# A change to a kernel

A Trainium2 kernel in Tile for eight cores. Each change is traced through the code before it is run; then its result is given, and at the end why.

## The reference

~~~python
import math
import jax, jax.numpy as jnp
from jax import lax
import numpy as np
D_MODEL = 1024
BATCH = 1
SEQ = 1024
DEPTH = 1
DEC_BATCH = 1
DEC_SEQ = 1024
PAST_LEN = 128
MIX_W = D_MODEL
POOL_W = MIX_W // 2
N_POOL = 4
POOL_GROUP = POOL_W // N_POOL
POOL_WINDOWS = (2, 4, 8, 16)
HEAD_DIM = 64
N_HEADS = (MIX_W - POOL_W) // HEAD_DIM
N_KV = 2
GROUP = N_HEADS // N_KV
Q_W = N_HEADS * HEAD_DIM
KV_W = N_KV * HEAD_DIM
IN_W = POOL_W + Q_W + 2 * KV_W
AX_DIM = HEAD_DIM // 2
ROPE_THETA = 10000.0
GRID_W = 64
Q_BLOCK = 128
D_FF = ((8 * D_MODEL // 3 + 255) // 256) * 256
PLE_DIM = 256
EPS = 1e-6
kernel_name = "hybrid_pool_gqa_axial_encoder"
def rms_norm(x, g):
    xf = x.astype(jnp.float32)
    y = xf * lax.rsqrt(jnp.mean(xf * xf, axis=-1, keepdims=True) + EPS)
    return (y * g.astype(jnp.float32)).astype(x.dtype)
def axial_rope_tables(seq):
    rows = seq // GRID_W
    row = jnp.repeat(jnp.arange(rows, dtype=jnp.float32), GRID_W)
    col = jnp.tile(jnp.arange(GRID_W, dtype=jnp.float32), rows)
    inv = 1.0 / (ROPE_THETA ** (jnp.arange(0, AX_DIM, 2, dtype=jnp.float32) / AX_DIM))
    ang = jnp.concatenate([row[:, None] * inv, col[:, None] * inv], axis=-1)
    return jnp.cos(ang), jnp.sin(ang)
def apply_rope(x, cos, sin):
    xf = x.astype(jnp.float32).reshape(*x.shape[:-1], HEAD_DIM // 2, 2)
    x0, x1 = xf[..., 0], xf[..., 1]
    c = cos[None, :, None, :]
    s = sin[None, :, None, :]
    out = jnp.stack([x0 * c - x1 * s, x0 * s + x1 * c], axis=-1)
    return out.reshape(x.shape).astype(x.dtype)
def pool_mixer(u, pool_w, pool_scale):
    B, S, _ = u.shape
    uf = u.astype(jnp.float32).reshape(B, S, N_POOL, POOL_GROUP)
    cs = jnp.concatenate([jnp.zeros((B, 1, N_POOL, POOL_GROUP), jnp.float32),
                          jnp.cumsum(uf, axis=1)], axis=1)
    t = jnp.arange(S)
    outs = []
    for g, w in enumerate(POOL_WINDOWS):
        lo = jnp.clip(t - w // 2, 0, S - 1)
        hi = jnp.clip(t + (w - 1 - w // 2), 0, S - 1)
        win = cs[:, hi + 1, g] - cs[:, lo, g]
        cnt = (hi - lo + 1).astype(jnp.float32)[None, :, None]
        outs.append(win / cnt - uf[:, :, g])
    m = jnp.stack(outs, axis=2).astype(u.dtype)
    y = jnp.einsum('bsgc,gcd->bsgd', m, pool_w)
    return y.reshape(B, S, POOL_W) * pool_scale
def block_attention(q, k, v):
    B, S, _, _ = q.shape
    nblk = S // Q_BLOCK
    scale = 1.0 / math.sqrt(HEAD_DIM)
    qb = q.reshape(B, nblk, Q_BLOCK, N_KV, GROUP, HEAD_DIM).transpose(1, 0, 2, 3, 4, 5)
    def one_block(qblk):
        s = jnp.einsum('bqkgd,bskd->bkgqs', qblk, k, preferred_element_type=jnp.float32) * scale
        p = jax.nn.softmax(s, axis=-1).astype(v.dtype)
        return jnp.einsum('bkgqs,bskd->bqkgd', p, v)
    o = lax.map(one_block, qb)
    return o.transpose(1, 0, 2, 3, 4, 5).reshape(B, S, Q_W)
def encoder_layer(x, p, ln_mix_pre, ln_mix_post, w_in, pool_w, pool_scale, q_norm, k_norm, w_out,
                  ln_ffn_pre, ln_ffn_post, w_gate, w_up, w_down, w_ple_proj, w_ple_gate, b_ple_gate):
    B, S, _ = x.shape
    cos, sin = axial_rope_tables(S)
    h = rms_norm(x, ln_mix_pre)
    z = h @ w_in
    u = z[..., :POOL_W]
    q = z[..., POOL_W:POOL_W + Q_W].reshape(B, S, N_HEADS, HEAD_DIM)
    k = z[..., POOL_W + Q_W:POOL_W + Q_W + KV_W].reshape(B, S, N_KV, HEAD_DIM)
    v = z[..., POOL_W + Q_W + KV_W:].reshape(B, S, N_KV, HEAD_DIM)
    pool_out = pool_mixer(u, pool_w, pool_scale)
    q = apply_rope(rms_norm(q, q_norm), cos, sin)
    k = apply_rope(rms_norm(k, k_norm), cos, sin)
    attn_out = block_attention(q, k, v)
    mix = jnp.concatenate([pool_out, attn_out], axis=-1) @ w_out
    x = x + rms_norm(mix, ln_mix_post)
    h = rms_norm(x, ln_ffn_pre)
    f = (jax.nn.silu(h @ w_gate) * (h @ w_up)) @ w_down
    x = x + rms_norm(f, ln_ffn_post)
    e = p @ w_ple_proj
    g = jax.nn.sigmoid((x @ w_ple_gate + b_ple_gate).astype(jnp.float32)).astype(x.dtype)
    return x + e * g
def setup_float32(seed: int = 0) -> dict:
    key = jax.random.key(0)
    ks = jax.random.split(key, 24)
    f32 = jnp.float32
    def nrm(k, shape, scale):
        return jax.random.normal(k, shape, f32) * scale
    def gain(k, shape):
        return 1.0 + 0.05 * jax.random.normal(k, shape, f32)
    return {
        "x_prompt": nrm(ks[0], (BATCH, SEQ, D_MODEL), 1.0),
        "x_sample": nrm(ks[1], (DEC_BATCH, DEC_SEQ, D_MODEL), 1.0),
        "p_prompt": nrm(ks[2], (DEPTH, BATCH, SEQ, PLE_DIM), 1.0),
        "p_sample": nrm(ks[3], (DEPTH, DEC_BATCH, DEC_SEQ, PLE_DIM), 1.0),
        "ln_mix_pre": gain(ks[4], (DEPTH, D_MODEL)),
        "ln_mix_post": gain(ks[5], (DEPTH, D_MODEL)),
        "w_in": nrm(ks[6], (DEPTH, D_MODEL, IN_W), D_MODEL ** -0.5),
        "pool_w": nrm(ks[7], (DEPTH, N_POOL, POOL_GROUP, POOL_GROUP), POOL_GROUP ** -0.5),
        "pool_scale": gain(ks[8], (DEPTH, POOL_W)),
        "q_norm": gain(ks[9], (DEPTH, HEAD_DIM)),
        "k_norm": gain(ks[10], (DEPTH, HEAD_DIM)),
        "w_out": nrm(ks[11], (DEPTH, MIX_W, D_MODEL), MIX_W ** -0.5),
        "ln_ffn_pre": gain(ks[12], (DEPTH, D_MODEL)),
        "ln_ffn_post": gain(ks[13], (DEPTH, D_MODEL)),
        "w_gate": nrm(ks[14], (DEPTH, D_MODEL, D_FF), D_MODEL ** -0.5),
        "w_up": nrm(ks[15], (DEPTH, D_MODEL, D_FF), D_MODEL ** -0.5),
        "w_down": nrm(ks[16], (DEPTH, D_FF, D_MODEL), D_FF ** -0.5),
        "w_ple_proj": nrm(ks[17], (DEPTH, PLE_DIM, D_MODEL), PLE_DIM ** -0.5),
        "w_ple_gate": nrm(ks[18], (DEPTH, D_MODEL, D_MODEL), D_MODEL ** -0.5),
        "b_ple_gate": nrm(ks[19], (DEPTH, D_MODEL), 0.02),
    }
def reference_float32(x_prompt, x_sample, p_prompt, p_sample, ln_mix_pre, ln_mix_post, w_in, pool_w, pool_scale,
              q_norm, k_norm, w_out, ln_ffn_pre, ln_ffn_post, w_gate, w_up, w_down,
              w_ple_proj, w_ple_gate, b_ple_gate):
    def trunk(x, p):
        for i in range(DEPTH):
            x = encoder_layer(x, p[i], ln_mix_pre[i], ln_mix_post[i], w_in[i], pool_w[i], pool_scale[i],
                              q_norm[i], k_norm[i], w_out[i], ln_ffn_pre[i], ln_ffn_post[i],
                              w_gate[i], w_up[i], w_down[i], w_ple_proj[i], w_ple_gate[i], b_ple_gate[i])
        return x
    y_prompt = trunk(x_prompt, p_prompt)
    y_sample = trunk(x_sample, p_sample)
    return (y_prompt, y_sample)
_drawn_inputs = setup_float32
def setup_float32(seed=0):
    import zlib
    import numpy as np
    out = dict(_drawn_inputs(seed))
    spreads = {}
    factors = {'q_norm': 8.0, 'k_norm': 8.0, 'b_ple_gate': 29.053}
    for name, (base, spread) in spreads.items():
        noise = np.random.default_rng([zlib.crc32(name.encode()), seed]).standard_normal(out[name].shape)
        drawn = base * np.exp(spread * noise) if base else spread * noise
        out[name] = __import__('jax').numpy.asarray(drawn.astype(out[name].dtype))
    for name, factor in factors.items():
        out[name] = (out[name] * factor).astype(out[name].dtype)
    return out
def setup_inputs():
    return {k: jnp.asarray(v).astype(jnp.bfloat16) for k, v in setup_float32(0).items()}
def reference(**inputs):
    out = reference_float32(**{k: v.astype(jnp.float32) for k, v in inputs.items()})
    return jax.tree.map(lambda v: v.astype(jnp.bfloat16), out)
~~~

## The kernel

This version passes the check below. Parts that the changes do not touch are left out, as marked.

~~~python
import contextlib
import types
import numpy as np
import concourse.bass as bass
import concourse.tile as tile
from concourse import mybir
from concourse.libnrt import PhysicalAddress, get_dma_mask_from_physical, logical_to_physical_core_id
from concourse.libnrt import TRN2_NUM_CORES_PER_NODE as NODE
BF = mybir.dt.bfloat16
F16 = mybir.dt.float16
F32 = mybir.dt.float32
ALU = mybir.AluOpType
ACT = mybir.ActivationFunctionType
AX = mybir.AxisListType
_SHARD = ("core_a", "core_b", "hbm")
EPS = 1e-6
WINDOWS = (2, 4, 8, 16)
MSCALE = 256.0
def input_shard_spec():
    return {
        "p_prompt": (None, None, _SHARD, None),
        "p_sample": (None, None, _SHARD, None),
    }
def _tables():
# ... lines 25 to 46 left out
    return rope, cnt.reshape(8, 512), mask.reshape(8, 32, 1)
def _route(logical, node_id_4):
    phys = [logical_to_physical_core_id(lg, node_id_4, trn_type="TRN2") for lg in (logical, logical - logical % 8)]
    return phys[1], get_dma_mask_from_physical(*phys)
def routes(arm):
    lg, node = arm.logical % NODE, arm.node_id_4
    first = lg - lg % 8
    total = sum(bin(_route(first + r, node)[1]).count("1") for r in range(1, 8))
    return (*_route(lg, node), total)
SAME_ARMS = [_route(lg, 0) for lg in range(NODE)] == [_route(lg, 1) for lg in range(NODE)]
def kernel(tc, ins, outs):
# ... lines 58 to 63 left out
    id16_d = nc.inline_tensor(np.eye(128, dtype=np.float16), name="ident_tab")
    xs = [ins["x_prompt"], ins["x_sample"]]
    ps = [ins["p_prompt"], ins["p_sample"]]
    w_in, w_out = ins["w_in"][0], ins["w_out"][0]
    w_gate, w_up, w_down = ins["w_gate"][0], ins["w_up"][0], ins["w_down"][0]
    w_pg, w_pp = ins["w_ple_gate"][0], ins["w_ple_proj"][0]
    ET = mybir.EngineType
    pid = nc.partition_id()
    with contextlib.ExitStack() as stack, (
        tc.sbuf_pool(name="wr", bufs=8)) as wr, (
        tc.sbuf_pool(name="cst", bufs=1)) as cst, (
        tc.sbuf_pool(name="act", bufs=1)) as act, (
        tc.sbuf_pool(name="tmp", bufs=2)) as tmp, (
        tc.psum_pool(name="ps", bufs=1)) as ps_pool, (
        tc.manual_schedule(engines={ET.PE, ET.SP, ET.Activation, ET.DVE, ET.Pool})):
        ph1 = stack.enter_context(contextlib.ExitStack())
        p1 = ph1.enter_context(tc.sbuf_pool(name="p1", bufs=1))
        def pbank(shape, dt=F32, tag="st", bufs=3):
            return ps_pool.tile(shape, dt, name="ps_" + tag, tag=tag, bufs=bufs)
        phS = stack.enter_context(contextlib.ExitStack())
        psS = phS.enter_context(tc.psum_pool(name="psS", bufs=1))
        def pbig(shape, dt=F32):
            return psS.tile(shape, dt, name="ps_s", tag="s", bufs=2)
        warm = cst.tile([128, 512], BF, name="warm")
        nc.vector.memset(warm[:], 0.0)
        wps = pbig([128, 2, 512])
        for i in range(9):
            nc.tensor.matmul(wps[:, 0, :], lhsT=warm[:, 0:128], rhs=warm[:], start=True, stop=True)
        nc.scalar.preload_act_table(ACT.Exp)
        x_sb = act.tile([128, 2, 1024], BF, name="x_sb")
        for t in range(2):
            nc.sync.dma_start(out=x_sb[:, t, :], in_=xs[t][0, bass.ds(pid * 128, 128), :])
        id16 = cst.tile([128, 128], F16, name="id16")
        nc.scalar.dma_start(out=id16[:], in_=id16_d[:, :])
        g8 = cst.tile([8, 2, 128], BF, name="g8")
        nc.scalar.dma_start(out=g8[:, 0, :], in_=ins["ln_mix_pre"][0].rearrange("(a b) -> a b", a=8))
        qkn = cst.tile([128, 2, 64], BF, name="qkn")
        nc.scalar.dma_start(out=qkn[:, 0, :], in_=ins["k_norm"][0].partition_broadcast(128))
        rope = cst.tile([128, 128], F32, name="rope")
        nc.scalar.dma_start(out=rope[:], in_=rope_d[bass.ds(pid * 128, 128), :])
        xh_sb = tmp.tile([128, 1024], BF, name="xh_sb", tag="h", bufs=2)[0:32, :]
        why = "pid is in range(8)"
        left = nc.s_assert_within((pid > 0) * (pid * 128 - 8), 0, 1016, skip_runtime_bounds_check_because=why)
        right = nc.s_assert_within((pid < 7) * (pid * 128 + 128), 0, 1016, skip_runtime_bounds_check_because=why)
        for t in range(2):
            nc.gpsimd.dma_start(out=xh_sb[t * 16:t * 16 + 8, :], in_=xs[t][0, bass.ds(left, 8), :])
            nc.gpsimd.dma_start(out=xh_sb[t * 16 + 8:t * 16 + 16, :], in_=xs[t][0, bass.ds(right, 8), :])
        hmask = cst.tile([32, 1], F32, name="hmask")
        nc.gpsimd.dma_start(out=hmask[:], in_=mask_d[bass.ds(pid * 32, 32), :])
        def wtile(src, ncols, pool=None, bufs=None):
            pool = pool or wr
            t_ = pool.tile([128, 4096], BF, name="wr", tag="wr")
            v = t_[:, 0:src.shape[1] * ncols].rearrange("p (a n) -> p a n", n=ncols)
            d = nc.sync.dma_start(out=v, in_=src)
            return v, d
        w_in_r = w_in.rearrange("(ko p) n -> p ko n", p=128)
        wkv, _ = wtile(w_in_r[:, :, 1024:1280], 256)
        kaug = p1.tile([65, 8, 2, 2, 128], F16, name="kaug")
        icnt = p1.tile([128, 4, 128], F16, name="icnt")
        nc.sync.dma_start(out=qkn[:, 1, :], in_=ins["q_norm"][0].partition_broadcast(128))
        wq = wr.tile([128, 4096], BF, name="wr", tag="wr").rearrange("p (a n) -> p a n", n=512)
        for hf in range(2):
            nc.sync.dma_start(out=wq[:, 4 * hf:4 * hf + 4, :], in_=w_in_r[:, 4 * hf:4 * hf + 4, 512:1024])
        nc.sync.dma_start(out=kaug[64:65].rearrange("o r g t k -> o (r g t k)"), in_=ones_d[:, :])
        nc.sync.dma_start(out=icnt[:].rearrange("p a b -> p (a b)"), in_=cnt_d[bass.ds(pid, 1), :].flatten().partition_broadcast(128))
        p_sb = p1.tile([128, 2, 256], BF, name="p_sb")
        for t in range(2):
            nc.sync.dma_start(out=p_sb[:, t, :], in_=ps[t][0, 0])
        wu, _ = wtile(w_in_r[:, :, 0:512], 512)
        nc.sync.dma_start(out=g8[:, 1, :], in_=ins["ln_ffn_pre"][0].rearrange("(a b) -> a b", a=8))
        ones = cst.tile([128, 128], F16, name="ones")
        nc.vector.memset(ones[:], 1.0)
        onesb = cst.tile([1, 128], BF, name="onesb")
        nc.vector.memset(onesb[:], 1.0)
        mhalf = cst.tile([128, 8], F32, name="mhalf")
        nc.vector.memset(mhalf[:], -0.5)
        vaug = p1.tile([128, 8, 2, 2, 65], BF, name="vaug")
        mine_v = p1.tile([128, 2, 2, 65], BF, name="mine_v")
        nc.vector.memset(mine_v[:, :, :, 64:65], 1.0)
        idb = cst.tile([128, 128], BF, name="idb")
        nc.vector.tensor_copy(idb[:], id16[:])
        def vtile():
            return tmp.tile([128, 16], F32, name="var", tag="var", bufs=4)
        def sstile():
            return tmp.tile([128, 2], F32, name="ss", tag="ss", bufs=6)
        def square(src, acc, parts=128):
            junk = tmp.tile([128, 1024], BF, name="junk", tag="junk", bufs=1)[0:parts, 0:src.free_size()]
            nc.scalar.activation(junk, src, ACT.Square, accum_out=acc)
        def power(v, parts=128, n=1):
            r = tmp.tile([128, 8], F32, name="rstd", tag="rstd", bufs=6)[0:parts, 0:n]
            nc.gpsimd.tensor_tensor(out=r, in0=v, in1=mhalf[0:parts, 0:n], op=ALU.pow)
            return r
        def mean_eps(ss, eps):
            v = vtile()
            nc.vector.tensor_scalar(out=v[:, 0:1], in0=ss[:, 0:1], scalar1=1.0 / 1024, scalar2=eps, op0=ALU.mult, op1=ALU.add)
            nc.vector.scalar_tensor_tensor(out=v[:, 1:2], in0=ss[:, 1:2], scalar=1.0 / 1024, in1=v[:, 0:1], op0=ALU.mult, op1=ALU.add)
            return v[:, 1:2]
        hT = p1.tile([128, 8, 2, 144], F16, name="hT")
        gT = cst.tile([128, 2, 8], F32, name="gT")
        def gain_T(i):
            pg8 = pbank([128, 8], BF)
            nc.tensor.transpose(pg8[:], g8[:, i, :], idb[0:8, 0:8])
            nc.vector.tensor_copy(gT[:, i, :], pg8[:])
        def x_T(t):
            pt = [pbank([128, 4, 128], BF) for _ in range(2)]
            for k in range(8):
                nc.tensor.transpose(pt[k // 4][:, k % 4, :], x_sb[:, t, k * 128:(k + 1) * 128], idb[:])
            for hf in range(2):
                ks = slice(hf * 4, hf * 4 + 4)
                if t and hf:
                    for k in range(4, 8):
                        nc.scalar.activation(hT[:, k, t, 8:136], pt[1][:, k - 4, :], ACT.Copy, scale=gT[:, 0, k:k + 1])
                else:
                    nc.vector.tensor_tensor(out=hT[:, ks, t, 8:136], in0=pt[hf][:], in1=gT[:, 0, ks].unsqueeze(2).to_broadcast([128, 4, 128]), op=ALU.mult)
        gain_T(0)
        ssx = sstile()
# ... lines 180 to 183 left out
        epsx = cst.tile([128, 2], F32, name="epsx")
        vx = vtile()[:, 0:2]
        nc.vector.tensor_scalar(out=vx, in0=ssx[:], scalar1=1.0 / 1024, scalar2=EPS, op0=ALU.mult, op1=ALU.add)
        nc.vector.tensor_scalar(out=epsx[:], in0=vx, scalar1=EPS, scalar2=None, op0=ALU.mult)
        rx = power(vx, n=2)
        def table(i, sc):
            C = cst.tile([128, 64], F32, name=f"C{i}")
            S = cst.tile([128, 64], F32, name=f"S{i}")
            gn = qkn[:, i, :]
            nc.vector.scalar_tensor_tensor(out=C[:], in0=gn, scalar=sc, in1=rope[:, 0:64], op0=ALU.mult, op1=ALU.mult)
            gp = gn.rearrange("p (i two) -> p i two", two=2)
            Sv = S[:].rearrange("p (i two) -> p i two", two=2)
            rv = rope[:, 64:128].rearrange("p (i two) -> p i two", two=2)
            for a in range(2):
                nc.vector.scalar_tensor_tensor(out=Sv[:, :, a], in0=gp[:, :, 1 - a], scalar=sc, in1=rv[:, :, a], op0=ALU.mult, op1=ALU.mult)
            return C, S
        def rope_square(src, na, nb):
            n = na * nb
            sq = tmp.tile([128, 512], F32, name="sq", tag="t2k", bufs=5)
            nc.scalar.activation(sq[:, 0:n * 64].rearrange("p (a b d) -> p a b d", a=na, d=64), src, ACT.Square)
            return sq
        def rope_norm(src, sq, na, nb, tab, eps_ap, out, eng):
            C, S = tab
# ... lines 207 to 209 left out
            V = nc.vector
            def v4(t_):
                return t_[:, 0:n * 64].rearrange("p (a b d) -> p a b d", a=na, d=64)
            def h4(ap, a):
                return ap.rearrange("p a b (i two) -> p a b i two", two=2)[:, :, :, :, a]
            ss = tmp.tile([128, 16], F32, name="ssh", tag="ssh", bufs=3)
            t1 = tmp.tile([128, 512], F32, name="t1", tag="t2k", bufs=5)
            t2 = tmp.tile([128, 512], F32, name="t2", tag="t2k", bufs=5)
            def bc(ap, shape):
                return ap.unsqueeze(1).unsqueeze(1).to_broadcast(shape)
# ... lines 220 to 232 left out
        mine_k = p1.tile([128, 2, 128], F16, name="mine_k")
        mine_ka = p1.tile([64, 2, 2, 128], F16, name="mine_ka")
        every = p1.tile([128, 8, 2, 128], F16, name="every")
# ... lines 236 to 239 left out
        kro = tmp.tile([128, 2, 2, 64], F16, name="kro", tag="kro", bufs=1)
# ... lines 241 to 245 left out
        qT = p1.tile([128, 2, 4, 128], F16, name="qT")
        qaug = p1.tile([65, 2, 2, 2, 2, 128], F16, name="qaug")
        pqs = [None, None]
        def q_proj(t, k0, k1):
            if k0 == 0:
                pqs[t] = pbig([128, 2, 512])
            for k in range(k0, k1):
                nc.tensor.matmul(pqs[t][:, 0, :], lhsT=hT[:, k, t, 8:136], rhs=wq[:, k, :], start=(k == 0), stop=(k == 7))
        def q_view(t):
            return pqs[t][:, 0, :].rearrange("p (a h d) -> p a h d", a=1, d=64)
        def q_norm(t, sq, eng):
            qro = tmp.tile([128, 4, 2, 64], F16, name="qro", tag="qro", bufs=2)
            rope_norm(q_view(t), sq, 1, 8, tab_q, epsx[:, t:t + 1], qro[:].rearrange("p j g d -> p g j d"), eng)
            return qro
        def rope_norm_pool(src, sq):
            G = nc.gpsimd
            C, S = tab_q
            S2 = S[:].rearrange("p (i two) -> p i two", two=2)
            qro = tmp.tile([128, 4, 2, 64], F16, name="qro", tag="qro", bufs=2)
            t1 = tmp.tile([128, 512], F32, name="t1", tag="t2k", bufs=5)
            t2 = tmp.tile([128, 512], F32, name="t2", tag="t2k", bufs=5)
            def v3(t_):
                return t_[:].rearrange("p (h d) -> p h d", d=64)
            def h3(t_, a):
                return t_[:].rearrange("p (h i two) -> p h i two", two=2, i=32)[:, :, :, a]
# ... lines 271 to 274 left out
            ss = tmp.tile([128, 16], F32, name="ssh", tag="ssh", bufs=3)
# ... lines 276 to 282 left out
        def q_transpose(t, qro):
            pqt = pbank([128, 4, 128], F16)
            for j in range(4):
                nc.tensor.transpose(pqt[:, j, :], qro[:, j, :, :].rearrange("p g d -> p (g d)"), id16[:])
            nc.scalar.copy(qT[:, t, :, :], pqt[:])
        def q_aug(t, eng):
            for g in range(2):
                eng(qaug[0:64, t, :, g, :, :], qT[g * 64:(g + 1) * 64, t, :, :].rearrange("p (h j) k -> p h j k", h=2))
# ... lines 291 to 295 left out
        qsq0 = rope_square(q_view(0), 1, 8)
        ph = pbank([128, 8, 32], BF)
        for k in range(8):
            nc.tensor.transpose(ph[:, k, :], xh_sb[:, k * 128:(k + 1) * 128], idb[0:32, 0:32])
        phv = ph[:].rearrange("p k (t s e) -> p k t s e", t=2, s=2)
        for t in range(2):
            for s in range(2):
                nc.vector.tensor_tensor(out=hT[:, :, t, s * 136:s * 136 + 8], in0=phv[:, :, t, s, :], in1=gT[:, 0, :].unsqueeze(2).to_broadcast([128, 8, 8]), op=ALU.mult)
        pk = pbank([128, 2, 128], F16)
        for t in range(2):
            nc.tensor.transpose(pk[:, t, :], kro[:, t, :, :].rearrange("p g d -> p (g d)"), id16[:])
        pka = pbank([128, 2, 2, 128], F16)
        for g in range(2):
            for t in range(2):
                nc.tensor.transpose(pka[0:64, g, t, :], kro[:, t, g, :], id16[:])
        nc.vector.tensor_copy(mine_k[:], pk[:])
        nc.scalar.copy(mine_ka[:], pka[0:64])
        vh = vtile()[0:32, 0:1]
        nc.vector.tensor_scalar(out=vh, in0=ssh, scalar1=1.0 / 1024, scalar2=EPS, op0=ALU.mult, op1=ALU.add)
        ue = p1.tile([128, 4, 288], F32, name="ue")
        rb = p1.tile([128, 2, 144], F32, name="rb")
        GB = [list(range(8))]
        with tc.collective(replica_groups=GB, shared_outs=[every[:], kaug[0:64], vaug[:]], sems=3) as cc:
            inc = cc.remote_dma_broadcast_einops(every[:].rearrange("p r t k -> p r (t k)"), mine_k[:].rearrange("p t k -> p (t k)"), remote_sem=cc.sems[0], repeat="R p f -> S p R f")
            inc = cc.remote_dma_broadcast_einops(kaug[0:64].rearrange("p r g t k -> p r (g t k)"), mine_ka[:].rearrange("p g t k -> p (g t k)"), remote_sem=cc.sems[1], repeat="R p f -> S p R f")
            inc = cc.remote_dma_broadcast_einops(vaug[:].rearrange("p r t g d -> p r (t g d)"), mine_v[:].rearrange("p t g d -> p (t g d)"), remote_sem=cc.sems[2], repeat="R p f -> S p R f")
            trigger = cc.last_trigger
            q_proj(1, 0, 8)
            q0 = q_norm(0, qsq0, nc.vector)
            rh = power(vh, 32)
            qs1 = tmp.tile([128, 512], F32, name="qs1", tag="t2k", bufs=5)
            nc.scalar.copy(qs1[:], pqs[1][:, 0, :])
            qsq1 = rope_square(q_view(1), 1, 8)
            q1 = rope_norm_pool(qs1, qsq1)
            rhm = tmp.tile([32, 1], F32, name="rhm", tag="rhm", bufs=1)
            dg = p1.tile([128, 3, 128], F16, name="dg")
            pT = act.tile([128, 2, 2, 128], BF, name="pT")
            ppt = pbank([128, 2, 2, 128], BF)
            for t in range(2):
                for k in range(2):
                    nc.tensor.transpose(ppt[:, t, k, :], p_sb[:, t, k * 128:(k + 1) * 128], idb[:])
            nc.scalar.copy(pT[:], ppt[:])
            def u_proj(g):
                pu = pbank([128, 288])
                for k in range(8):
                    nc.tensor.matmul(pu[:], lhsT=wu[:, k, g * 128:(g + 1) * 128], rhs=hT[:, k, :, :].rearrange("p t e -> p (t e)"), start=(k == 0), stop=(k == 7))
                    if k == 3:
                        yield
                nc.scalar.copy(ue[:, g, :], pu[:])
                yield
            def u_scale(g):
                nc.gpsimd.tensor_tensor(out=ue[:, g, :], in0=ue[:, g, :], in1=rb[:].rearrange("p t e -> p (t e)"), op=ALU.mult)
            fl0 = u_proj(0)
            next(fl0)
            next(fl0)
            fl1 = u_proj(1)
            next(fl1)
            q_transpose(0, q0)
            cc.wait_inc(cc.sems[0], inc, acquire=[every[:]])
            cc.wait_inc(cc.sems[1], inc, acquire=[kaug[0:64]])
            cc.wait_inc(cc.sems[2], inc, acquire=[vaug[:]])
        poolw = p1.tile([128, 4, 128], BF, name="poolw")
        first = nc.sync.dma_start(out=poolw[:], in_=ins["pool_w"][0].rearrange("g c d -> c g d"))
        tc.add_manual_dep(first.ins, trigger.ins.name, mybir.DependencyInfo(mybir.DependencyClass.Sync, mybir.DependencyReason.DATA), reason="the exchange goes first")
        pscale = p1.tile([128, 512], BF, name="pscale")
        nc.sync.dma_start(out=pscale[:], in_=ins["pool_scale"][0].partition_broadcast(128))
        w_out_r = w_out.rearrange("(ko p) n -> p ko n", p=128)
        wo = [wtile(w_out_r[:, 4 * i:4 * i + 4, :], 1024)[0] for i in range(2)]
        gains = {}
        wpp = act.tile([128, 2, 1024], BF, name="wpp")
        nc.sync.dma_start(out=wpp[:], in_=w_pp.rearrange("(ko p) n -> p ko n", p=128))
        gains["ln_mix_post"] = cst.tile([128, 1024], BF, name="ln_mix_post")
        nc.sync.dma_start(out=gains["ln_mix_post"][:], in_=ins["ln_mix_post"][0].partition_broadcast(128))
        bple = cst.tile([1, 1024], BF, name="bple")
        nc.sync.dma_start(out=bple[:], in_=ins["b_ple_gate"][0:1, :])
        wg_r = w_gate.rearrange("(ko p) n -> p ko n", p=128)
        wu_r = w_up.rearrange("(ko p) n -> p ko n", p=128)
        wgt, wut = [], []
        def load_gu(i, pg=None, pu=None):
            n = min(512, 2816 - 512 * i)
            wgt.append(wtile(wg_r[:, :, 512 * i:512 * i + n], n, pg)[0])
            wut.append(wtile(wu_r[:, :, 512 * i:512 * i + n], n, pu)[0])
        for i in range(3):
            load_gu(i)
        mixT = act.tile([128, 8, 2, 128], BF, name="mixT")
        mT = p1.tile([128, 4, 2, 128], BF, name="mT")
        def mixer():
            uev = ue[:].rearrange("p g (t e) -> p g t e", t=2)
            nc.gpsimd.tensor_tensor(out=poolw[:], in0=poolw[:], in1=pscale[:].rearrange("p (g d) -> p g d", g=4), op=ALU.mult)
            prev = uev
            for g in range(4):
                w = WINDOWS[g]
                sh = max(1, w // 4)
                lo, hi = w // 2, 144 - (w // 2 - 1)
                a = p1.tile([128, 4, 2, 144], F32, name="a", tag="a", bufs=2)
                src = prev if g == 0 else prev[:, 1:5 - g]
                if g == 0:
                    i0, i1 = src[:, :, :, lo - 1:hi - 1], src[:, :, :, lo:hi]
                else:
                    i0, i1 = src[:, :, :, lo - sh:hi - sh], src[:, :, :, lo + sh:hi + sh]
                for t in range(2):
                    nc.gpsimd.tensor_tensor(out=a[:, 0:4 - g, t, lo:hi], in0=i0[:, :, t], in1=i1[:, :, t], op=ALU.add)
                md = tmp.tile([128, 2, 128], F32, name="md", tag="md", bufs=2)
                nc.gpsimd.tensor_tensor(out=md[:], in0=a[:, 0, :, 8:136], in1=icnt[:, g:g + 1, :].to_broadcast([128, 2, 128]), op=ALU.mult)
                nc.gpsimd.tensor_tensor(out=mT[:, g, :, :], in0=md[:], in1=uev[:, g, :, 8:136], op=ALU.subtract)
                prev = a
                if g == 0:
                    q_aug(1, nc.gpsimd.tensor_copy)
        poolws = poolw
        def pool_out(g):
            py = pbank([128, 2, 128])
            nc.tensor.matmul(py[:], lhsT=poolws[:, g, :], rhs=mT[:, g, :, :], start=True, stop=True)
            nc.vector.tensor_copy(mixT[:, g, :, :], py[:])
        e_sb = act.tile([128, 1024], BF, name="e_sb")
        def e_proj(t, hf, pe):
            for k in range(2):
                nc.tensor.matmul(pe[:], lhsT=pT[:, t, k, :], rhs=wpp[:, k, hf * 512:(hf + 1) * 512], start=(k == 0), stop=(k == 1))
        def e_first(hf):
            pe = pbank([128, 512])
            e_proj(0, hf, pe)
            nc.scalar.copy(e_sb[:, hf * 512:(hf + 1) * 512], pe[:])
        pmaxs = [tmp.tile([128, 2, 2, 2], F32, name=f"pmax{n}", tag="pmax", bufs=4) for n in range(4)]
        def s_unit(n, j2, c):
            t, h = n // 2, n % 2
            sp = pbig([128, 2, 512])
            for g in range(2):
                nc.tensor.matmul(sp[:, g, :], lhsT=qT[g * 64:(g + 1) * 64, t, 2 * h + j2, :],
                                 rhs=every[g * 64:(g + 1) * 64, 4 * c:4 * c + 4, t, :], start=True, stop=True)
            nc.vector.tensor_reduce(out=pmaxs[n][:, c, :, j2], in_=sp[:], axis=AX.X, op=ALU.max)
        negms = [None] * 4
        def neg_max(n):
            mx = tmp.tile([128, 4], F32, name="mx", tag="mx", bufs=2)
            nc.vector.tensor_tensor(out=mx[:].rearrange("p (g j) -> p g j", g=2), in0=pmaxs[n][:, 0], in1=pmaxs[n][:, 1], op=ALU.max)
            negms[n] = tmp.tile([128, 4], F16, name="negm", tag="negm", bufs=2)
            nc.vector.tensor_scalar(out=negms[n][:], in0=mx[:], scalar1=-1.0 / MSCALE, scalar2=None, op0=ALU.mult)
        def m_row(n):
            t, h = n // 2, n % 2
            pm = pbank([128, 512])
            for i in range(4):
                nc.tensor.matmul(pm[64:65, i * 128:(i + 1) * 128], lhsT=negms[n][:, i:i + 1], rhs=id16[:], start=True, stop=True)
            nc.scalar.copy(qaug[64:65, t, h].rearrange("p g j k -> p (g j k)"), pm[64:65, :])
        attns = [tmp.tile([128, 2, 4, 64], BF, name=f"attn{t}", tag="attn", bufs=2) for t in range(2)]
        LAG = 3
        def attn_steps(n):
            t, h = n // 2, n % 2
            po = pbank([128, 4, 65], tag="o", bufs=1)
            pend = []
            def pv(kb, PT):
                for i in range(4):
                    nc.tensor.matmul(po[:, i, :], lhsT=PT[:, i, :], rhs=vaug[:, kb, t, i // 2, :], start=(kb == 0 and i == 0), stop=(kb == 7 and i == 3), skip_group_check=True)
            for kb in range(8):
# ... lines 447 to 449 left out
                PT = p1.tile([128, 4, 128], BF, name="PT", tag="PT", bufs=6)
# ... lines 451 to 457 left out
            rs = tmp.tile([128, 4], F32, name="rs", tag="rs", bufs=2)
# ... lines 459 to 461 left out
        def attn_T(n):
            t, h = n // 2, n % 2
            pa = pbank([128, 2, 128], BF)
            for g in range(2):
                nc.tensor.transpose(pa[:, g, :], attns[t][:, g, 2 * h:2 * h + 2, :].rearrange("p j d -> p (j d)"), idb[:])
            for g in range(2):
                (nc.scalar.copy if n in (0, 3) else nc.vector.tensor_copy)(mixT[:, 4 + 2 * g + h, t, :], pa[:, g, :])
        def chain():
            for n in range(4):
                yield from attn_steps(n)
# ... lines 472 to 486 left out
        def fills():
            yield from fl1
            for g in range(2, 4):
                yield from u_proj(g)
            q_transpose(1, q1)
            yield
# ... lines 493 to 521 left out
        def pwide(dt=F32):
            return [psW.tile([128, 512], dt, name="ps_w", tag="w") for _ in range(2)]
        x1 = act.tile([128, 2, 1024], F32, name="x1")
        h2T = act.tile([128, 8, 2, 128], F16, name="h2T")
        KO = ((4, 6, 5, 7, 0, 1, 2, 3), (0, 1, 2, 3, 4, 6, 5, 7))
        def half_stats(src, st, hf, gain, eps):
            square(src[:], st.ss[:, hf:hf + 1])
            if hf:
                st.r = power(mean_eps(st.ss, eps))
            nc.vector.tensor_tensor(out=st.sg[:, hf * 512:hf * 512 + 512], in0=src[:], in1=gain[:, hf * 512:hf * 512 + 512], op=ALU.mult)
        def post_norm(st, base, out):
            for hf in range(2):
                sl = slice(hf * 512, hf * 512 + 512)
                nc.vector.scalar_tensor_tensor(out=out[:, sl], in0=st.sg[:, sl], scalar=st.r, in1=base[:, sl], op0=ALU.mult, op1=ALU.add)
        def stats():
            return types.SimpleNamespace(ss=sstile(), sg=tmp.tile([128, 1024], F32, name="sgn", tag="n", bufs=1), pm=pwide())
# ... lines 538 to 553 left out
        def mid_norm(t):
# ... lines 555 to 562 left out
            hs[t] = tmp.tile([128, 1024], F16, name="h", tag="h", bufs=2)
# ... lines 564 to 567 left out
        def h2_T(t):
            pt = [pbank([128, 4, 128], F16) for _ in range(2)]
            for k in range(8):
                nc.tensor.transpose(pt[k // 4][:, k % 4, :], hs[t][:, k * 128:(k + 1) * 128], id16[:])
            nc.vector.tensor_tensor(out=h2T[:, 0:4, t, :], in0=pt[0][:], in1=gT[:, 1, 0:4].unsqueeze(2).to_broadcast([128, 4, 128]), op=ALU.mult)
            for k in range(4, 8):
                nc.scalar.activation(h2T[:, k, t, :], pt[1][:, k - 4, :], ACT.Copy, scale=gT[:, 1, k:k + 1])
        aT = act.tile([128, 22, 2, 128], BF, name="aT")
        def ffn(b, t0, nt):
            pg = psW.tile([128, 2, 256], F32, name="ps_w", tag="w") if b % 2 else pbank([128, 2, 256])
            i, o = b // 4, (b % 4) * 128
            n = nt * 128
            for a, w in enumerate((wgt, wut)):
                for k in range(8):
                    nc.tensor.matmul(pg[:, a, 0:n], lhsT=w[i][:, k, o:o + 128], rhs=h2T[:, k, t0:t0 + nt, :].rearrange("p t e -> p (t e)"), start=(k == 0), stop=(k == 7))
            th = tmp.tile([128, 256], F32, name="th", tag="th", bufs=3)
            nc.scalar.activation(th[:, 0:n], pg[:, 0, 0:n], ACT.Tanh, scale=0.5)
            sg = tmp.tile([128, 256], F32, name="sg", tag="sg", bufs=3)
            nc.vector.scalar_tensor_tensor(out=sg[:, 0:n], in0=th[:, 0:n], scalar=1.0, in1=pg[:, 0, 0:n], op0=ALU.add, op1=ALU.mult)
            nc.vector.tensor_tensor(out=aT[:, b, t0:t0 + nt, :].rearrange("p t e -> p (t e)"), in0=pg[:, 1, 0:n], in1=sg[:, 0:n], op=ALU.mult)
        def steps(it, n):
            for _ in range(n):
                next(it, None)
        w0, w1 = w_out_steps(0, False), w_out_steps(1, True)
        m0, m1 = mid_norm(0), mid_norm(1)
        for i in range(8):
            next(at)
            if i == 1:
                m_row(3)
            for g in ((0,), (1,), (2, 3))[i] if i < 3 else ():
                pool_out(g)
            if i == 6:
                attn_T(2)
            steps(w0, 2)
        for i in range(3):
            next(at)
            steps(w1, 1)
        next(at)
        next(m0)
        steps(w1, 3)
        for _ in at:
            pass
        next(m0)
        steps(w1, 3)
        attn_T(3)
        next(m0)
        next(m0)
        steps(w1, 3)
        e_first(0)
# ... lines 617 to 619 left out
        for b in range(early):
# ... lines 621 to 623 left out
            if b < 4:
                next(m1)
            if b == 5:
                e_first(1)
# ... lines 628 to 639 left out
        gains["ln_ffn_post"] = p2.tile([128, 1024], BF, name="ln_ffn_post")
        nc.sync.dma_start(out=gains["ln_ffn_post"][:], in_=ins["ln_ffn_post"][0].partition_broadcast(128))
        wpg_r = w_pg.rearrange("(ko p) n -> p ko n", p=128)
        wpg = [wtile(wpg_r[:, 4 * i:4 * i + 4, :], 1024)[0] for i in range(2)]
        for b in range(b0):
            ffn(b, 1, 1)
        for b in range(b0, 22):
            ffn(b, 0, 2)
        x2 = p2.tile([128, 2, 1024], F32, name="x2")
        x2T = p2.tile([128, 8, 2, 128], BF, name="x2T")
        gath = [wgt[3], wut[3], wgt[4], wut[4]]
        xbs = [None, None]
        def down_half(t, hf, pd, at=None, then=None):
            for k in range(22):
                if k == at:
                    then()
                nc.tensor.matmul(pd[hf][:], lhsT=aT[:, k, t, :], rhs=wd[k // 4][:, k % 4, hf * 512:(hf + 1) * 512], start=(k == 0), stop=(k == 21))
        def down_norm(t, st):
            post_norm(st, x1[:, t, :], x2[:, t, :])
            xbs[t] = tmp.tile([128, 1024], BF, name="xb", tag="h", bufs=2)
            for hf in range(2):
                nc.scalar.copy(xbs[t][:, hf * 512:hf * 512 + 512], x2[:, t, hf * 512:hf * 512 + 512])
        def x2_T(t):
            pt = [pbank([128, 4, 128], BF) for _ in range(2)]
            for k in range(8):
                nc.tensor.transpose(pt[k // 4][:, k % 4, :], xbs[t][:, k * 128:(k + 1) * 128], idb[:])
            for hf in range(2):
                (nc.scalar.copy if hf else nc.vector.tensor_copy)(x2T[:, hf * 4:hf * 4 + 4, t, :], pt[hf][:])
        pieces = [(0, 0, 512), (0, 512, 512)] + [(1, 0, 256), (1, 256, 256), (1, 512, 256), (1, 768, 128), (1, 896, 128)]
        gv = [gath[t * 2 + c // 512][:, :, c % 512:c % 512 + n] for t, c, n in pieces]
        def ple_mm(t, c, n):
            sl = slice(c, c + n)
            pgt = pbank([128, 512])[:, 0:n]
            nc.tensor.matmul(pgt, lhsT=onesb[:], rhs=bple[:, sl], start=True, stop=False)
            for k in range(8):
                nc.tensor.matmul(pgt, lhsT=x2T[:, k, t, :], rhs=wpg[k // 4][:, k % 4, sl], start=False, stop=(k == 7))
            return pgt
        ys = [None] * len(pieces)
        def ple_gate(i, pgt):
            t, c, n = pieces[i]
            sl = slice(c, c + n)
            sg = tmp.tile([128, 512], F32, name="sgm", tag="t2k", bufs=5)[:, 0:n]
            nc.scalar.activation(sg, pgt, ACT.Tanh, scale=0.5)
            yield
            m = tmp.tile([128, 512], F32, name="eg", tag="t2k", bufs=5)[:, 0:n]
            e = e1[c // 512][:, c % 512:c % 512 + n] if t else e_sb[:, sl]
            nc.vector.scalar_tensor_tensor(out=m, in0=sg, scalar=1.0, in1=e, op0=ALU.add, op1=ALU.mult)
            yield
            ys[i] = tmp.tile([128, 512], BF, name="y", tag="y", bufs=5)[:, 0:n]
            nc.vector.scalar_tensor_tensor(out=ys[i], in0=m, scalar=0.5, in1=x2[:, t, sl], op0=ALU.mult, op1=ALU.add)
        def send(cc, i):
            t, c, n = pieces[i]
            for arm in tc.SwitchCoreId([ET.Pool, ET.SP], n=NODE if SAME_ARMS else 2 * NODE):
                dst, mine, total = routes(arm)
                pa = PhysicalAddress.from_phys(dst)
                if arm.logical % 8:
                    cc.remote_dma(gv[i][:, arm.logical % 8, :], ys[i], remote_sem=cc.sems[i], pid=pa.pnc, routing_id=pa.rid, dma_engine_mask=mine)
                else:
                    if i == 0:
                        cc.wait_entry_barrier(synchronizes=[gt[:] for gt in gath])
                    cc.wait_inc(cc.sems[i], total, acquire=[gv[i][:, 1:8, :]])
                    nc.sync.dma_start(out=outs[t][0, 0:128, c:c + n], in_=ys[i])
                    nc.sync.dma_start(out=outs[t][0, 128:1024, c:c + n].rearrange("(r p) f -> p r f", p=128), in_=gv[i][:, 1:8, :])
        def half(t, hf, st, at=None, then=None):
            down_half(t, hf, st.pm, at, then)
            half_stats(st.pm[hf], st, hf, gains["ln_ffn_post"], 4 * EPS)
        st = stats()
        half(0, 0, st)
        half(0, 1, st)
        down_norm(0, st)
        with tc.collective(replica_groups=GB, shared_outs=[gt[:] for gt in gath], sems=len(pieces)) as cc:
            st = stats()
            half(1, 0, st, 17, lambda: x2_T(0))
            for _ in ple_gate(0, ple_mm(*pieces[0])):
                pass
            send(cc, 0)
            half(1, 1, st)
            g1 = ple_gate(1, ple_mm(*pieces[1]))
            next(g1)
            e1 = pwide()
            for hf in range(2):
                e_proj(1, hf, e1[hf])
            down_norm(1, st)
            next(g1)
            x2_T(1)
            for _ in g1:
                pass
            send(cc, 1)
            for i in range(2, len(pieces)):
                for _ in ple_gate(i, ple_mm(*pieces[i])):
                    pass
                send(cc, i)
        stack.close()
~~~

## The check

Each version is built for the chip and then run in the instruction-level simulator with its race detector on. The run must end, and the outputs must be finite and agree with the reference within bounds. A version can fail by a data race, a semaphore race, a deadlock, NaN or inf, wrong values, a read of memory that it has not written, or a refusal by the build. The simulator fills memory that was never written with NaN and refuses most reads of bytes that still belong to an earlier tile. Tile gives a tile its slot at its first write; tiles of one tag take their slots in the order in which the code first writes them, while other ready work may be reordered; a deadlock over slots is found when the kernel is built. The race detector takes semaphore waits and drains, with what follows from them, as order. Queue order serves between TensorE's matmuls and transposes, except in the row-tile case below; on another engine it does not order a compute instruction's write after an earlier compute instruction's read, whatever the distance. It also counts as data races, when nothing orders them, two engines on one PSUM bank and 32-partition quadrant, reads included; two matmuls from different row tiles of one tiling mode into one bank and quadrant; and two Pool instructions in which different Q7 cores both read or both write the same 16 partitions, the cores being counted from each operand's start partition. A wait on an engine's compute instruction covers its earlier compute instructions. Most reads of SBUF or PSUM bytes last written under another tensor's name are refused, padding included.

## Change 1, to the kernel above

~~~diff
--- before.py
+++ after.py
@@ -133,8 +133,6 @@
         nc.sync.dma_start(out=g8[:, 1, :], in_=ins["ln_ffn_pre"][0].rearrange("(a b) -> a b", a=8))
         ones = cst.tile([128, 128], F16, name="ones")
         nc.vector.memset(ones[:], 1.0)
-        onesb = cst.tile([1, 128], BF, name="onesb")
-        nc.vector.memset(onesb[:], 1.0)
         mhalf = cst.tile([128, 8], F32, name="mhalf")
         nc.vector.memset(mhalf[:], -0.5)
         vaug = p1.tile([128, 8, 2, 2, 65], BF, name="vaug")
@@ -366,8 +364,9 @@
         nc.sync.dma_start(out=wpp[:], in_=w_pp.rearrange("(ko p) n -> p ko n", p=128))
         gains["ln_mix_post"] = cst.tile([128, 1024], BF, name="ln_mix_post")
         nc.sync.dma_start(out=gains["ln_mix_post"][:], in_=ins["ln_mix_post"][0].partition_broadcast(128))
-        bple = cst.tile([1, 1024], BF, name="bple")
-        nc.sync.dma_start(out=bple[:], in_=ins["b_ple_gate"][0:1, :])
+        bple = cst.tile([128, 1024], BF, name="bple")
+        nc.gpsimd.memset(bple[:], 0.0)
+        nc.sync.dma_start(out=bple[0:1, :], in_=ins["b_ple_gate"][0:1, :])
         wg_r = w_gate.rearrange("(ko p) n -> p ko n", p=128)
         wu_r = w_up.rearrange("(ko p) n -> p ko n", p=128)
         wgt, wut = [], []
@@ -655,24 +654,31 @@
                     then()
                 nc.tensor.matmul(pd[hf][:], lhsT=aT[:, k, t, :], rhs=wd[k // 4][:, k % 4, hf * 512:(hf + 1) * 512], start=(k == 0), stop=(k == 21))
         def down_norm(t, st):
-            post_norm(st, x1[:, t, :], x2[:, t, :])
             xbs[t] = tmp.tile([128, 1024], BF, name="xb", tag="h", bufs=2)
-            for hf in range(2):
-                nc.scalar.copy(xbs[t][:, hf * 512:hf * 512 + 512], x2[:, t, hf * 512:hf * 512 + 512])
-        def x2_T(t):
-            pt = [pbank([128, 4, 128], BF) for _ in range(2)]
+            for a, b in ((0, 256), (256, 512), (512, 1024)):
+                nc.vector.scalar_tensor_tensor(out=xbs[t][:, a:b], in0=st.sg[:, a:b], scalar=st.r, in1=x1[:, t, a:b], op0=ALU.mult, op1=ALU.add)
+            for a in range(0, 1024, 512):
+                sl = slice(a, a + 512)
+                nc.gpsimd.tensor_scalar(out=x2[:, t, sl], in0=st.sg[:, sl], scalar1=st.r, scalar2=None, op0=ALU.mult)
+                nc.gpsimd.tensor_tensor(out=x2[:, t, sl], in0=x2[:, t, sl], in1=x1[:, t, sl], op=ALU.add)
+        def x2_T(t, pt):
             for k in range(8):
                 nc.tensor.transpose(pt[k // 4][:, k % 4, :], xbs[t][:, k * 128:(k + 1) * 128], idb[:])
             for hf in range(2):
                 (nc.scalar.copy if hf else nc.vector.tensor_copy)(x2T[:, hf * 4:hf * 4 + 4, t, :], pt[hf][:])
-        pieces = [(0, 0, 512), (0, 512, 512)] + [(1, 0, 256), (1, 256, 256), (1, 512, 256), (1, 768, 128), (1, 896, 128)]
+        def t_banks():
+            return [pbank([128, 4, 128], BF) for _ in range(2)]
+        pieces = [(0, 0, 512), (0, 512, 256), (0, 768, 256)] + [(1, 256 * i, 256) for i in range(4)]
         gv = [gath[t * 2 + c // 512][:, :, c % 512:c % 512 + n] for t, c, n in pieces]
-        def ple_mm(t, c, n):
-            sl = slice(c, c + n)
-            pgt = pbank([128, 512])[:, 0:n]
-            nc.tensor.matmul(pgt, lhsT=onesb[:], rhs=bple[:, sl], start=True, stop=False)
+        def ple_bias(i, tag="st", bufs=3):
+            t, c, n = pieces[i]
+            pgt = pbank([128, 512], tag=tag, bufs=bufs)[:, 0:n]
+            nc.tensor.matmul(pgt, lhsT=ones[:], rhs=bple[:, c:c + n], start=True, stop=False, skip_group_check=True)
+            return pgt
+        def ple_mm(i, pgt):
+            t, c, n = pieces[i]
             for k in range(8):
-                nc.tensor.matmul(pgt, lhsT=x2T[:, k, t, :], rhs=wpg[k // 4][:, k % 4, sl], start=False, stop=(k == 7))
+                nc.tensor.matmul(pgt, lhsT=x2T[:, k, t, :], rhs=wpg[k // 4][:, k % 4, c:c + n], start=False, stop=(k == 7), skip_group_check=True)
             return pgt
         ys = [None] * len(pieces)
         def ple_gate(i, pgt):
@@ -685,21 +691,27 @@
             e = e1[c // 512][:, c % 512:c % 512 + n] if t else e_sb[:, sl]
             nc.vector.scalar_tensor_tensor(out=m, in0=sg, scalar=1.0, in1=e, op0=ALU.add, op1=ALU.mult)
             yield
-            ys[i] = tmp.tile([128, 512], BF, name="y", tag="y", bufs=5)[:, 0:n]
+            ys[i] = tmp.tile([128, n], BF, name="y", tag=f"y{n}", bufs=6 if n == 256 else 1)[:]
             nc.vector.scalar_tensor_tensor(out=ys[i], in0=m, scalar=0.5, in1=x2[:, t, sl], op0=ALU.mult, op1=ALU.add)
+        NP, OWN_LEAD = len(pieces), 2
         def send(cc, i):
-            t, c, n = pieces[i]
             for arm in tc.SwitchCoreId([ET.Pool, ET.SP], n=NODE if SAME_ARMS else 2 * NODE):
                 dst, mine, total = routes(arm)
                 pa = PhysicalAddress.from_phys(dst)
-                if arm.logical % 8:
-                    cc.remote_dma(gv[i][:, arm.logical % 8, :], ys[i], remote_sem=cc.sems[i], pid=pa.pnc, routing_id=pa.rid, dma_engine_mask=mine)
+                r = arm.logical % 8
+                if r:
+                    cc.remote_dma(gv[i][:, r, :], ys[i], remote_sem=cc.sems[i], local_sem=cc.sems[NP], pid=pa.pnc, routing_id=pa.rid, dma_engine_mask=mine)
+                    if i == NP - 1:
+                        cc.wait_inc(cc.sems[NP], NP * bin(mine).count("1"), acquire_for_writing=ys, block_collective=True)
                 else:
                     if i == 0:
                         cc.wait_entry_barrier(synchronizes=[gt[:] for gt in gath])
-                    cc.wait_inc(cc.sems[i], total, acquire=[gv[i][:, 1:8, :]])
+                    t, c, n = pieces[i]
                     nc.sync.dma_start(out=outs[t][0, 0:128, c:c + n], in_=ys[i])
-                    nc.sync.dma_start(out=outs[t][0, 128:1024, c:c + n].rearrange("(r p) f -> p r f", p=128), in_=gv[i][:, 1:8, :])
+                    for j in range(max(0, i - OWN_LEAD), NP if i == NP - 1 else i - OWN_LEAD + 1):
+                        t, c, n = pieces[j]
+                        cc.wait_inc(cc.sems[j], total, acquire=[gv[j][:, 1:8, :]])
+                        nc.sync.dma_start(out=outs[t][0, 128:1024, c:c + n].rearrange("(r p) f -> p r f", p=128), in_=gv[j][:, 1:8, :])
         def half(t, hf, st, at=None, then=None):
             down_half(t, hf, st.pm, at, then)
             half_stats(st.pm[hf], st, hf, gains["ln_ffn_post"], 4 * EPS)
@@ -707,26 +719,40 @@
         half(0, 0, st)
         half(0, 1, st)
         down_norm(0, st)
-        with tc.collective(replica_groups=GB, shared_outs=[gt[:] for gt in gath], sems=len(pieces)) as cc:
+        with tc.collective(replica_groups=GB, shared_outs=[gt[:] for gt in gath], sems=NP + 1) as cc:
             st = stats()
-            half(1, 0, st, 17, lambda: x2_T(0))
-            for _ in ple_gate(0, ple_mm(*pieces[0])):
-                pass
-            send(cc, 0)
+            pt = t_banks()
+            p0 = ple_bias(0)
+            half(1, 0, st, 17, lambda: x2_T(0, pt))
+            p1_ = ple_bias(1, "o", 1)
+            for i, pgt in ((0, p0), (1, p1_)):
+                for _ in ple_gate(i, ple_mm(i, pgt)):
+                    pass
+                send(cc, i)
+            p2_ = ple_bias(2)
             half(1, 1, st)
-            g1 = ple_gate(1, ple_mm(*pieces[1]))
-            next(g1)
+            p3_ = ple_bias(3, "o", 1)
+            g2 = ple_gate(2, ple_mm(2, p2_))
+            next(g2)
             e1 = pwide()
             for hf in range(2):
                 e_proj(1, hf, e1[hf])
             down_norm(1, st)
-            next(g1)
-            x2_T(1)
-            for _ in g1:
+            next(g2)
+            pt = t_banks()
+            p4_ = ple_bias(4)
+            x2_T(1, pt)
+            for _ in g2:
                 pass
-            send(cc, 1)
-            for i in range(2, len(pieces)):
-                for _ in ple_gate(i, ple_mm(*pieces[i])):
+            send(cc, 2)
+            pn = p3_
+            nxt = p4_
+            for i in range(3, NP):
+                ple_mm(i, pn)
+                g = ple_gate(i, pn)
+                next(g)
+                pn, nxt = nxt, (ple_bias(i + 2) if i + 2 < NP else None)
+                for _ in g:
                     pass
                 send(cc, i)
         stack.close()
~~~

### Trace

**1. Hunks in order.**
- `onesb` and its memset go.
- `bple` grows from `[1, 1024]` to `[128, 1024]`, with a Pool memset and then the row-0 DMA.
- `down_norm` has DVE write `xbs[t]` in three slices, and Pool write `x2` by `tensor_scalar` and an in-place add. The two ACT copies go.
- `x2_T` takes its banks from `t_banks`.
- `pieces` becomes one of 512 and six of 256.
- `ple_bias` takes tag "st" or "o" and issues the bias matmul early. `ple_mm` accumulates onto it.
- `ys` tags become `y512` (1 buffer) and `y256` (6).
- `send` gains `local_sem=cc.sems[NP]`, a final `wait_inc`, and gather waits on rank 0 delayed by two.
- The tail is reordered, and `sems=NP + 1`.

**2. Is the widened bias row right?** `lhsT=ones[:]` is F16 [128,128], filled by `nc.vector.memset(ones[:], 1.0)`. `rhs=bple[:, c:c + n]` is BF, zero except row 0. The contraction over 128 partitions gives bple[0] in every output row, as K=1 did. An F16 by BF pair already occurs in `lhsT=hT[:, k, t, 8:136], rhs=wq[:, k, :]`. All 128 rows are written under the name `bple`: the memset covers everything and the DMA overwrites row 0. The two writes overlap, so Tile orders the DMA after the memset. No printed line still names `onesb`.

**3. Can the SP queue block on the Pool memset for ever?** SP's `bple` DMA waits for Pool. Pool's earlier work is the halo loads, `power`, `rope_norm_pool` and the first exchange. Their inputs come from SP loads issued before `bple`. `mixer`, which needs `poolw`, is queued behind the memset, and `poolw` is loaded ahead of `bple` on SP. There is no cycle, only a delay.

**4. Are the Pool instructions of `down_norm` legal and ordered?** `st.sg` and `x1` are SBUF F32. `st.r` comes from `power`, a `tmp` tile in SBUF, so no PSUM operand reaches GpSimd. The Trainium skill warns that consecutive Pool instructions are no barrier between the Q7 cores. Here all operands start at partition 0, so each core touches only its own 16 partitions, and Tile adds the wait for the read of `x2` after its write. The add works in place at equal addresses. `x2` is written whole, in two halves per `t`, before `ple_gate` reads `x2[:, t, sl]` on DVE; that crosses engines on a tracked tile.

**5. Is `sgn`, with bufs=1, overwritten too early?** The second `stats()` asks for a new `sgn`. Its first write is in `half_stats` of half(1,0), on DVE. The old tile's release covers all accessors, including Pool's two `tensor_scalar` reads, which sit before any Pool wait of the collective. `xbs[t]` (tag "h", 2 buffers) gets slices 0:256, 256:512 and 512:1024, all 1024 columns, from the same fp32 expression as before.

**6. The "st" banks, three slots.** The first writes run in this order: p0 (bias 0), then pt[0] and pt[1] at `k == 17`. That is three live tiles in three slots. pt is freed by the two copies in `x2_T`, p0 by the Tanh of gate 0. Next comes p2_, written by its bias before half(1,1). Then p4_, pt[0], pt[1]: with p2_ that makes four tiles. The last one needs p2_'s release, which is its Tanh at `next(g2)`, queued on ACT before `x2_T(1, pt)`. That Tanh needs only `ple_mm(2, p2_)`, earlier on PE. No slot cycle appears.

**7. The "o" bank.** `[128, 512]` F32 is exactly 2 KiB, one bank, and a PSUM tile is padded to a bank anyway. The `po` tiles are finished with attention. p1_ is written after half(1,0) and read by gate 1's Tanh. p3_ takes the slot after half(1,1), when that Tanh is already queued. Part of `attn_steps` is left out, which does not alter this order.

**8. Does anything clear the bias bits before accumulation?** Bias 0 has start=True and `ple_mm` start=False, with a whole half(1,0) and eight transposes between them. The Trainium skill says a `first_mm` clears only the 2 KiB bank it writes. The down matmuls write psW banks and the transposes pt banks; p0 holds a bank alone. The same holds for p1_ to p6. So accumulation adds onto the bias, and PE order puts bias before sum.

**9. The loop from 3 to 6.**
- i=3: pn=p3_, then pn=p4_, nxt=bias(5).
- i=4: p4_ is used, pn=bias(5), nxt=bias(6).
- i=5: bias(5) is used, pn=bias(6), nxt=None.
- i=6: bias(6) is used.

Each piece meets its own bias. `bias(5)` and `bias(6)` take "st" slots freed by pt and p2_. e1 is used for t=1 at c//512 of 0,0,1,1, with columns 0:256 and 256:512.

**10. Pieces and gather views.** Piece 1 maps to gath[1] columns 0:256, piece 2 to gath[1] 256:512, and pieces 3–6 to gath[2] and gath[3] in halves. They are disjoint and cover 2×1024 columns. `ys` now takes 1024 + 6×512 = 4096 bytes against 5120, and no y slot is ever reused.

**11. Rank 0's delayed waits.** For i=0 the range is (0, -1), for i=1 (0, 0): both empty. i=2 gives j=0, i=3 j=1, i=4 j=2, i=5 j=3, and i=6 gives range(4, 7): 4, 5, 6. Every j is waited on once, each on its own semaphore to `total`, before the DMA reads gv[j]. The own rows go out with piece i. The entry barrier stays at i=0. Other ranks' transfers do not depend on these waits, so delaying them blocks nobody.

**12. The local semaphore.** Can `cc.sems[NP]` be met by a wrong mix of increments? Index 7 exists with `sems=NP + 1`. Each sending core issues seven transfers under the same mask `mine`, and its one wait asks `NP * bin(mine).count("1")`, the full sum. The Trainium skill warns about two DMAs sharing a semaphore when an intermediate count is awaited; here only the final total is, so no partial set satisfies it. That a local completion counts one per masked engine matches how `total` counts the remote side, though the printed lines do not prove it. On rank 0 the semaphore is neither incremented nor awaited. At i=6 all seven entries of `ys` are set, gate 6 having run first.

**13. Could Pool deadlock across the sends?** Pool's order is: down_norm(0), send 0, send 1, `power` of half(1,1), down_norm(1), send 2 and on. Send 0 and send 1 wait for y(0) and y(1), which need x2 of t=0, earlier on Pool. Send 2 needs y(2), also t=0. Sends 3–6 need x2 of t=1, before send 2. The order is consistent.

**14. Weighing.** No fault followed from any step. The riskiest new access is the seven sends counted on one local semaphore, closed by the full-sum wait `cc.wait_inc(cc.sems[NP], NP * bin(mine).count("1"), ...)`. Next is the early bias held in its own bank, closed by `pbank` giving a whole bank. The forecast is that the version passes, with the builder's treatment of `local_sem` as the remaining doubt.

Verdict before the run: it passes the check (chance of passing: 75 in 100).

### Result

The version passed the check.

## Why change 1 passed

A near version gave wrong values:

~~~text
AssertionError: relative error 4.748152e-02 > 2e-2
assert 0.04748152204465675 < 0.02
~~~

From that version to this one:

~~~diff
--- before.py
+++ after.py
@@ -366,5 +366,6 @@
         nc.sync.dma_start(out=gains["ln_mix_post"][:], in_=ins["ln_mix_post"][0].partition_broadcast(128))
         bple = cst.tile([128, 1024], BF, name="bple")
-        nc.sync.dma_start(out=bple[:], in_=ins["b_ple_gate"][0].partition_broadcast(128))
+        nc.gpsimd.memset(bple[:], 0.0)
+        nc.sync.dma_start(out=bple[0:1, :], in_=ins["b_ple_gate"][0:1, :])
         wg_r = w_gate.rearrange("(ko p) n -> p ko n", p=128)
         wu_r = w_up.rearrange("(ko p) n -> p ko n", p=128)
@@ -673,5 +674,5 @@
             t, c, n = pieces[i]
             pgt = pbank([128, 512], tag=tag, bufs=bufs)[:, 0:n]
-            nc.scalar.copy(pgt, bple[:, c:c + n])
+            nc.tensor.matmul(pgt, lhsT=ones[:], rhs=bple[:, c:c + n], start=True, stop=False, skip_group_check=True)
             return pgt
         def ple_mm(i, pgt):
~~~

The place that could most easily break is the early bias in `ple_bias`, followed much later by `ple_mm` with `start=False` throughout. What keeps it right is `nc.tensor.matmul(pgt, lhsT=ones[:], rhs=bple[:, c:c + n], start=True, stop=False, skip_group_check=True)`. It clears the bank's written-bits, writes the bias and sets the bits of its columns, so the eight later matmuls add onto it.

The near version wrote the same bank with `nc.scalar.copy(pgt, bple[:, c:c + n])`. The PSUM skill page gives the deciding rule: VectorE and ScalarE writes neither set nor clear the bits, and a matmul without `first_mm` adds where a bit is set and overwrites where it is clear. Earlier users of these banks leave bits clear: the 2-byte transposes into the `pbank` tiles, and `ffn`, whose `start=True` on `pg[:, 1, 0:n]` clears the whole bank and then sets bits only from column 256 on. Where the bits were clear, the first matmul of `ple_mm` overwrote the bias. That fits finite values and `relative error 4.748152e-02 > 2e-2`; the message does not name the columns.

The two `bple` forms belong to their `ple_bias`: the copy needs the bias on every partition, while the all-ones `lhsT` sums 128 rows, so only row 0 may be non-zero. `nc.gpsimd.memset(bple[:], 0.0)` provides that.

In between, each bias tile has a bank to itself, so no other `start=True` clears its bits.

On a chip. No chip run of this version is shown, and a pass in the simulator leaves that open.

The trace in hindsight. Step 8 decided it: it names `start=True` on the bias and finds no clear before `ple_mm`. Step 14 ranked this second, behind the local semaphore.

Three side statements are false. Step 3, "Their inputs come from SP loads issued before `bple`": `rope`, `g8[:, 0, :]` and the `k_norm` row come through `nc.scalar.dma_start`, the halo rows and `hmask` through `nc.gpsimd.dma_start`. Step 9, "slots freed by pt and p2_": by step 6 the second `pt` bank takes the slot of `p2_`, so the two banks of `pt`, or `p4_` after its Tanh, free the later slots.

Step 12, "On rank 0 the semaphore is neither incremented nor awaited": the join of the arms pads a smaller count up to the largest over the arms, and the end of the kernel waits for every announced count, on rank 0 too.

Step 12's local count per engine was a guess; the run ended in the simulator, which settles that doubt there only.

To carry over. When a PSUM accumulation in a bank of its own is seeded ahead of its matmuls, check that the seed is itself a matmul with `start=True` and that no other `start=True` and no 1- or 2-byte transpose reaches the bank before the sum; a non-zero seed written by ScalarE or VectorE is lost wherever the written-bits are clear.
